# A change to a kernel

A Trainium2 kernel in raw Bass. Each change is traced through the code before it is run; then its result is given, and at the end why.

## The inputs

From the reference program:

~~~python
D_MODEL = 2048
BATCH = 1
SEQ = 256
DEPTH = 1
HY_WIDTH = D_MODEL // 2
HY_ORDER = 2
FILT_EMB = 33
FILT_BANDS = (FILT_EMB - 1) // 2
FILT_HIDDEN = 64
MIN_DECAY = math.log(1e-2) / 1.5
MAX_DECAY = math.log(1e-2) / 0.3
SG_CHUNK = 128
SG_GROUPS = 8
SG_WIDTH = D_MODEL // 2
SG_HEAD_DIM = SG_WIDTH // SG_GROUPS
N_HY_COLS = 3 * HY_WIDTH
N_SG_COLS = 2 * SG_WIDTH
N_GATE_COLS = 2 * D_MODEL
N_IN = N_HY_COLS + N_SG_COLS + N_GATE_COLS
N_EXPERT_GROUPS = 4
EXPERTS_PER_GROUP = 4
N_EXPERTS = N_EXPERT_GROUPS * EXPERTS_PER_GROUP
TOP_K_INNER = 2
D_EXPERT = D_MODEL // 4
EPS = 1e-6
kernel_name = 'hybrid_hyena_sgu_hmoe_encoder'
~~~

The reference program's inputs, by name, type and shape:

~~~text
x: float32 [1, 256, 2048]
g_mix: float32 [1, 2048]
w_in: float32 [1, 2048, 9216]
b_in: float32 [1, 9216]
conv_w: float32 [1, 3, 3072]
conv_b: float32 [1, 3072]
filt_w1: float32 [1, 33, 64]
filt_b1: float32 [1, 64]
filt_w2: float32 [1, 64, 64]
filt_b2: float32 [1, 64]
filt_w3: float32 [1, 64, 4096]
filt_freq: float32 [1, 64]
hy_skip: float32 [1, 2, 1024]
sg_ln_g: float32 [1, 1024]
sg_ln_b: float32 [1, 1024]
sg_w: float32 [1, 8, 128, 128]
sg_b: float32 [1, 8, 128]
w_hy_out: float32 [1, 1024, 2048]
w_sg_out: float32 [1, 1024, 2048]
w_out: float32 [1, 2048, 2048]
g_ffn: float32 [1, 2048]
w_rg: float32 [1, 2048, 4]
b_rg: float32 [1, 4]
w_re: float32 [1, 4, 2048, 4]
b_re: float32 [1, 4, 4]
w_gate: float32 [1, 16, 2048, 512]
w_up: float32 [1, 16, 2048, 512]
w_down: float32 [1, 16, 512, 2048]
g_final: float32 [2048]
~~~

## The kernel

This version passes the check below. Parts that the changes do not touch are left out, as marked.

~~~python
import math
from contextlib import ExitStack
import concourse.bass as bass
from concourse import mybir
F32 = mybir.dt.float32
F32R = mybir.dt.float32r
I32 = mybir.dt.int32
ACT = mybir.ActivationFunctionType
ALU = mybir.AluOpType
AX = mybir.AxisListType.X
P = 128
L = 256
TB = L // P
D = 2048
KD = D // P
W = D // 2
CT = W // P
N = 512
# ... lines 19 to 25 left out
CAP = 128
EPS = 1e-6
CONSTS = 10
UK = 2
# ... lines 30 to 39 left out
def build(nc, x, w_in, w_hy_out, w_sg_out, w_out, w_gate, w_up, w_down, b_in, filt_w3, hy_skip,
# ... lines 41 to 44 left out
    with ctx:
# ... lines 46 to 49 left out
        def region(name, words, *layouts):
            made = []
            for layout in layouts:
                with ExitStack() as sub:
                    made.append([sub.enter_context(nc.sbuf_tensor(n, s, d)) for n, s, d in layout])
            sb(name, [P, words])
            return made
# ... lines 57 to 64 left out
        ident = sb("ident", [P, P])
        before = sb("before", [P, P])
# ... lines 67 to 70 left out
        conv_w = sb("conv_w", [P, 3 * CT, 3])
        conv_b = sb("conv_b", [P, 3 * CT])
        b_hy = sb("b_hy", [P, 3 * CT])
        g_mix = sb("g_mix", [P, KD])
        fvec = sb("fvec", [P, 4])
        sgb = sb("sgb", [P, CT])
# ... lines 77 to 82 left out
        (x_tok,), (prod_y, k_resp), (zt, zpad), (x2_tok,) = region(
            "region_x", TB * D,
            [("x_tok", [P, TB, D], F32)],
            [("prod_y", [P, 4, N], F32), ("k_resp", [P, 4, N], F32)],
            [("zt", [P, TB, N], F32), ("zpad", [P, 4, L + 2], F32)],
            [("x2_tok", [P, TB, D], F32)])
        (z_all, v_tok), (_, yhy_hi, yhy_lo), (gf_row, h_t), moe = region(
            "region_z", 4 * CT * L,
            [("z_all", [P, 3, CT * L], F32), ("v_tok", [P, TB, W], F32)],
            [("skip_v", [P, CT * L], F32), ("yhy_hi", [P, CT * L], F32R), ("yhy_lo", [P, CT * L], F32R)],
            [("gf_row", [P, D], F32), ("h_t", [P, KD, L], F32)],
            [("sil", [P, N], F32), ("prod", [P, N], F32), ("perm", [P, TB, CAP], F32),
             ("perm_t", [P, TB * CAP], F32R), ("skip_m", [P, 2 * L], F32),
# ... lines 96 to 105 stand in the diff
            [("gl_row", [P, D], F32)])
        filt_a, filt_b, filt_c, w1s, w2s, zp = filt_mem
        vt = z_all[:, 0]
        a2 = sb("a2", [P, 2, L])
        sig = sb("sig", [P, TB, N])
        oh = sb("oh", [P, 12, TB, 4])
        posi = sb("posi", [P, 9, TB])
        comb = sb("comb", [P, TB, 4])
        combg = sb("combg", [P, 4])
        lesel = sb("lesel", [P, TB, 16])
        logits = sb("logits", [P, TB, 20])
        rounds = sb("rounds", [P, 1], I32)
        bank = ctx.enter_context(nc.psum_tensor("bank", [P, 8, N], F32))
        ld = [sem(f"weights_loaded_{i}") for i in range(RAW)]
        hi_done, lo_done, unit_done = sem("hi_done"), sem("lo_done"), sem("unit_done")
        x_in = [sem(f"x_in_{c}") for c in range(D // N)]
        bias_in = [sem("bias_in_0"), sem("bias_in_1")]
        S = {n: sem(n) for n in (
# ... lines 124 to 134 stand in the diff
            def __init__(self, eng, s):
                self.eng, self.s, self.base, self.k = eng, s, 0, 0
            def link(self, ins):
                ins.then_inc(self.s, 1)
                self.k += 1
                self.eng.wait_ge(self.s, self.base + self.k)
            def enter(self, base):
                self.base, self.k = base, 0
        feat_hi_k = feat_hi[:].rearrange("p (k t) -> p k t", k=KD)
        feat_lo_k = feat_lo[:].rearrange("p (k t) -> p k t", k=KD)
        mid_hi_k = mid_hi[:].rearrange("p (k t) -> p k t", k=CT)
        mid_lo_k = mid_lo[:].rearrange("p (k t) -> p k t", k=CT)
        yhy_hi_k = yhy_hi[:].rearrange("p (k t) -> p k t", k=CT)
        yhy_lo_k = yhy_lo[:].rearrange("p (k t) -> p k t", k=CT)
# ... lines 149 to 151 left out
        vt_c = vt.rearrange("p (c t) -> p c t", c=CT)
        z_flat = z_all[:].rearrange("p r n -> p (r n)")
# ... lines 154 to 157 left out
        def _(sp):
            def load(idx8, u, src):
# ... lines 160 to 162 left out
                sp.dma_start(raw[:, u % RAW], src).then_inc(ld[u % RAW], 16)
# ... lines 164 to 169 left out
            def bias_chunk(k, col):
                sp.dma_start(bias[:, k], b_in[0:1, bass.ds(col, N)].partition_broadcast(P)).then_inc(bias_in[k], 16)
            for c in range(4):
                if c >= 2:
                    sp.wait_ge(S["biased"], c - 1)
# ... lines 175 to 183 left out
            def gate_turns(p8, col, proj, biased):
                with sp.Fori(1, 3) as o:
                    for h in range(2):
                        sp.wait_ge(S["biased"], 2 * o + (biased + h - 3))
                        at = sp.snap((2 * o + h) * N)
# ... lines 189 to 195 left out
            sp.wait_ge(S["ot_ready"], 5)
            for b in range(TB):
                sp.dma_start(x2_tok[:, b], x[0, b * P:(b + 1) * P]).then_inc(S["x_again"], 16)
# ... lines 199 to 201 left out
            def expert(i8, pos, e, kinds):
                for kind in kinds:
                    if kind in "gu":
                        w = (w_gate if kind == "g" else w_up)[0]
                        for u in range(8):
                            src = w[bass.ds(e, 1), u * UK * P:(u + 1) * UK * P, :].rearrange(
# ... lines 208 to 210 left out
                    else:
                        for c in range(4):
                            for u in range(2):
                                src = w_down[0][bass.ds(e, 1), u * UK * P:(u + 1) * UK * P,
# ... lines 215 to 236 left out
        def _(pool):
            pool.memset(minus_half[:], -0.5).then_inc(S["half_in"], 1)
            pool.wait_ge(S["half_in"], 1)
            for n in range(4):
                pool.wait_ge(S["var_ready"], n + 1)
                pool.tensor_tensor(rstd[:, n], var[:, n], minus_half[:], ALU.pow).then_inc(S["rstd_ready"], 1)
        @block.scalar
        def _(act):
            order = Order(act, S["act_order"])
            def split_hi(i8, u, nxt=None):
# ... lines 247 to 250 left out
                nc.scalar.activation(w_hi[:, u % SPLIT], raw[:, u % RAW], ACT.Copy).then_inc(hi_done, 1)
# ... lines 252 to 256 left out
            act.dma_start(ident[:], ident_in).then_inc(S["ident_ready"], 16)
            act.dma_start(g_mix[:], g_mix_c).then_inc(S["g_mix_in"], 16)
            def filter_load():
                for dst, src in ((fvec, filt_vec), (w1s, filt_w1[0]), (w2s, filt_w2), (zp, zpos)):
                    act.dma_start(dst[:], src).then_inc(S["filt_in"], 16)
            def consts_load():
                for dst, src in ((conv_w, conv_w_c), (conv_b, conv_b_c), (b_hy, b_hy_c), (sgb, sg_b_t),
                                 (before, before_in), (ones, ones_in), (slots, slots_in), (rank, rank_in),
                                 (wr, w_router), (brt, b_router.partition_broadcast(P))):
                    act.dma_start(dst[:], src).then_inc(S["consts_in"], 16)
            def x_evac(q):
                act.wait_ge(S["x_t"], q + 1)
                for j in range(2):
                    k = 2 * q + j
                    ins = nc.scalar.activation(feat_hi_k[:, k], bank[:, 4 + q % 4, j * L:(j + 1) * L], ACT.Copy,
                                               scale=g_mix[:, k:k + 1])
                    ins.then_inc(S["x_hi"], 1)
# ... lines 274 to 276 left out
            def gelu(c):
                act.wait_ge(S["biased"], c + 1)
                nc.scalar.activation(wide_t[:, 0:2, bass.ds(c * N, N)], wide_t[:, 0:2, bass.ds(c * N, N)],
                                     ACT.Gelu).then_inc(S["gelu_done"], 1)
            def filter_sine(n, dst):
                act.wait_ge(S["f_arg"], n)
                nc.scalar.activation(dst, filt_c[0:HID if n == 1 else P], ACT.Sin).then_inc(S["f_sin"], 1)
            def z_evac(c, parity):
                act.wait_ge(unit_done, 8 * (B8 + c) + 8)
                for b in range(TB):
                    ins = nc.scalar.activation(zt[:, b], pair(parity)[:, b], ACT.Copy, scale=rstd[:, 0, b:b + 1])
                ins.then_inc(S["zt_ready"], 1)
            def z_bias(c):
# ... lines 290 to 293 left out
                for j in range(4):
                    ins = nc.scalar.activation(zpad[:, j, 1:L + 1], bank[:, 4 + j // 2, (j % 2) * L:(j % 2 + 1) * L],
                                               ACT.Identity, bias=b_hy[:, bass.ds(4 * c + j, 1)])
                ins.then_inc(S["zpad_ready"], 1)
            def mix_evac_hi():
                act.wait_ge(S["ysg_t"], 1)
                for q in range(4):
                    nc.scalar.activation(mid_hi[:, q * N:(q + 1) * N], bank[:, 4 + q], ACT.Copy).then_inc(S["ysg_hi"], 1)
            def ln_load():
                act.wait_ge(S["a2_ready"], 1)
                act.dma_start(lng[:], ln_g.partition_broadcast(P)).then_inc(S["sg_in"], 16)
                act.dma_start(lnb[:], ln_b.partition_broadcast(P)).then_inc(S["sg_in"], 16)
                act.dma_start(sgw[:], sg_w_t).then_inc(S["sg_in"], 16)
            def table_load():
                act.wait_ge(S["mix_done"], 1)
                act.dma_start(dft_f[:], dft).then_inc(S["tables_in"], 16)
                act.dma_start(dft_i[:], idft).then_inc(S["tables_in"], 16)
            act.wait_ge(S["g_mix_in"], 16)
            x_evac(0)
            splits(A8, 0, 52, {
# ... lines 314 to 316 left out
                18: [lambda: filter_sine(2, a2[:, 0])], 22: [ln_load], 20: [lambda: gelu(1)], 28: [lambda: gelu(2)],
# ... lines 318 to 324 left out
            def h3_load(o, h):
                w3v = filt_w3[0].rearrange("h (d o n) -> d h o n", d=2, o=2)
                for d in range(2):
                    act.dma_start(w3s[d * HID:(d + 1) * HID, :],
                                  w3v[d, :, bass.ds(o, 1), h * N:(h + 1) * N].rearrange("h o n -> h (o n)")
                                  ).then_inc(S[f"h3_in_{h}"], 16)
                act.dma_start(dec[:], decay[:, :, h * N:(h + 1) * N]).then_inc(S[f"h3_in_{h}"], 16)
                act.dma_start(hp_skip[:], hy_skip[0, bass.ds(o, 1), h * N:(h + 1) * N]).then_inc(S[f"h3_in_{h}"], 16)
            def v_evac(o):
                for q in range(4):
                    act.wait_ge(S["v_t"], 4 * o + q + 1)
# ... lines 336 to 346 stand in the diff
            def next_h3(s, o, h):
                act.wait_ge(S["hsd_ready"], s + 1)
                h3_load(o, h)
# ... lines 350 to 363 stand in the diff
                act.wait_ge(S["m_t"], n + 1)
                for q in range(2):
                    ins = nc.scalar.activation(dst[:, q * N:(q + 1) * N], bank[:, 4 + q], ACT.Copy)
# ... lines 367 to 375 stand in the diff
            act.dma_start(gl_row[:], g_final.partition_broadcast(P)).then_inc(S["gl_in"], 16)
            m_evac(2, feat_hi[:, 2 * N:4 * N])
            def square(c):
                act.wait_ge(S["x_mid"], c + 1)
                for b in range(TB):
                    nc.scalar.activation(sig[:, b], x2_tok[:, b, c * N:(c + 1) * N], ACT.Square,
                                         accum_out=stat[:, 48 + 4 * b + c:49 + 4 * b + c]).then_inc(S["sumsq2"], 1)
            def h_evac(c):
                act.wait_ge(S["h_tr"], c + 1)
                nc.scalar.activation(h_t[:, 4 * c:4 * c + 2].rearrange("p k t -> p (k t)"), bank[:, 4],
                                     ACT.Copy).then_inc(S["h_ev_act"], 1)
            hooks = {4: [lambda: m_evac(3, feat_hi[:, 6 * N:8 * N])]}
            for c in range(3):
                hooks[8 * c + 12] = [lambda c=c: square(c)]
                hooks[8 * c + 15] = [lambda c=c: h_evac(c)]
            splits(E8, 4, 32, hooks)
            square(3)
            h_evac(3)
            act.wait_ge(S["rstd_ready"], 3)
            act.wait_ge(S["h_tr"], 4)
            for b in range(TB):
                nc.scalar.activation(wide_t[:, b], wide_t[:, b], ACT.Copy,
                                     scale=rstd[:, 2, b:b + 1]).then_inc(S["h_norm"], 1)
            act.wait_ge(S["r_mm"], 1)
            nc.scalar.activation(perm_t[:, 0:P], ident[:], ACT.Copy, scale=0.0)
            nc.scalar.activation(perm_t[:, P:2 * P], ident[:], ACT.Copy, scale=0.0).then_inc(S["perm_t_s"], 1)
# ... lines 402 to 405 left out
            def gather_evac(n, q, src):
                act.wait_ge(S["ga_mm"], 4 * n + q + 1)
                nc.scalar.activation(mid_hi[:, q * N:(q + 1) * N], bank[:, src], ACT.Copy).then_inc(S["ga_hi"], 1)
            def y_evac(q):
                nc.scalar.activation(y_hi[:, q * N:(q + 1) * N], bank[:, 4 + q], ACT.Copy).then_inc(S["yg_hi"], 1)
# ... lines 411 to 415 left out
            def group(i8, i):
# ... lines 417 to 423 left out
                def perm_evac():
                    act.wait_ge(S["perm_tr"], i + 1)
                    act.wait_ge(S["sc_mm"], 8 * i + 8)
                    nc.scalar.activation(perm_t[:], bank[:, 3, 0:L], ACT.Copy).then_inc(S["perm_t_s"], 1)
# ... lines 428 to 434 left out
                def act_split_hi(e):
# ... lines 436 to 438 left out
                    nc.scalar.activation(act_hi[:, e % 2], bank[:, 2], ACT.Copy).then_inc(S["act_hi_s"], 1)
# ... lines 440 to 462 left out
        def _(dve):
# ... lines 464 to 466 left out
            def splits(i8, lo_, hi_, hooks={}):
                for u in range(lo_, hi_):
                    dve.wait_ge(hi_done, 8 * i8 + u + 1)
                    V.tensor_tensor(w_lo[:, u % SPLIT], raw[:, u % RAW], w_hi[:, u % SPLIT],
                                    ALU.subtract).then_inc(lo_done, 1)
                    for f in hooks.get(u, ()):
                        f()
            def mean_square(n, src):
                V.tensor_scalar(var[:, n], src, 1.0 / D, EPS, ALU.mult, ALU.add).then_inc(S["var_ready"], 1)
            def x_evac(q):
                dve.wait_ge(S["x_hi"], 2 * q + 2)
                for j in range(2):
                    k = 2 * q + j
                    V.scalar_tensor_tensor(feat_lo_k[:, k], bank[:, 4 + q % 4, j * L:(j + 1) * L], g_mix[:, k:k + 1],
                                           feat_hi_k[:, k], ALU.mult, ALU.subtract).then_inc(S["x_lo"], 1)
# ... lines 482 to 493 left out
            def filter_sign():
                dve.wait_ge(S["f_sin"], 2)
                V.tensor_scalar(a2[:, 1], a2[:, 0], fvec[:, 3:4], None, ALU.mult).then_inc(S["a2_ready"], 1)
            def sg_add(c, par):
                dve.wait_ge(unit_done, 8 * (A8 + c) + 8)
                dve.wait_ge(bias_in[par], 16 * (c // 2 + 1))
                dve.wait_ge(S["rstd_ready"], 1)
                for b in range(TB):
                    ins = V.scalar_tensor_tensor(wide_t[:, b, c * N:(c + 1) * N], pair(par)[:, b],
                                                 rstd[:, 0, b:b + 1], bias[:, par], ALU.mult, ALU.add)
                ins.then_inc(S["biased"], 1)
            moments = stat[:, 8:12].rearrange("p (b m) -> p b m", m=2)
            def ln_moments():
# ... lines 507 to 511 left out
                V.tensor_scalar(var[:, 1], moments[:, :, 1], EPS, None, ALU.add).then_inc(S["var_ready"], 1)
            def layer_norm(b):
# ... lines 514 to 518 left out
                V.tensor_tensor(v, v, lnb[:], ALU.add).then_inc(S["ln_done"], 1)
            oh_flat = oh[:].rearrange("p a b c -> p (a b c)")
            def mix():
                dve.wait_ge(S["mix_done"], 1)
                for g in range(8):
                    V.scalar_tensor_tensor(wide_t[:, :, g * P:(g + 1) * P],
# ... lines 525 to 527 left out
                                           ALU.add, ALU.mult).then_inc(S["ysg"], 1)
            def mix_evac_lo():
                for q in range(4):
                    dve.wait_ge(S["ysg_hi"], q + 1)
                    V.tensor_tensor(mid_lo[:, q * N:(q + 1) * N], bank[:, 4 + q], mid_hi[:, q * N:(q + 1) * N],
                                    ALU.subtract).then_inc(S["ysg_lo"], 1)
            def conv(c):
                dve.wait_ge(S["zpad_ready"], c + 1)
                dve.wait_ge(S["consts_in"], 16 * CONSTS)
                dst = z_flat[:, bass.ds(c * 4 * L, 4 * L)].rearrange("p (j t) -> p j t", j=4)
                w = conv_w[:, bass.ds(4 * c, 4), :]
                cb = conv_b[:, bass.ds(4 * c, 4)]
                for tap in range(3):
                    for j in range(4):
                        z = zpad[:, j, tap:tap + L]
                        if tap == 0:
                            ins = V.tensor_scalar(dst[:, j], z, w[:, j, 0:1], cb[:, j:j + 1], ALU.mult, ALU.add)
                        else:
                            ins = V.scalar_tensor_tensor(dst[:, j], z, w[:, j, tap:tap + 1], dst[:, j],
                                                         ALU.mult, ALU.add)
                    if tap < 2:
                        link(ins)
                ins.then_inc(S["conv_done"], 1)
# ... lines 551 to 562 left out
            splits(A8, 0, 52, hooks)
            k0 = order.base + order.k
            with dve.Fori(1, 3) as h:
                order.enter(k0 + 4 * (h - 1))
                for p in range(2):
                    splits(B8 + 2 * h + p, 4, 12, {6: [lambda: conv(2 * h + p - 1)]})
                assert order.k == 4
            order.enter(k0 + 8)
# ... lines 571 to 576 stand in the diff
                dve.wait_ge(S[f"h3_in_{h}"], 64 * o + 64)
# ... lines 578 to 601 stand in the diff
                    ins = V.scalar_tensor_tensor(sig[:, b], bank[:, b], rstd[:, 0, b:b + 1], bias[:, par],
                                                 ALU.mult, ALU.add)
                ins.then_inc(S["biased"], 1)
            def merge(n, chunk, add):
                dve.wait_ge(S["sig_ready"], n + 1)
                dst = wide_t[:, :, bass.ds(chunk * N, N)]
                if add:
                    link(V.tensor_tensor(sig[:], bank[:, 2:4], sig[:], ALU.mult))
                    V.tensor_tensor(dst, dst, sig[:], ALU.add).then_inc(S["merged_ready"], 1)
                else:
                    V.tensor_tensor(dst, bank[:, 2:4], sig[:], ALU.mult).then_inc(S["merged_ready"], 1)
            def gate_done(i8, u):
                dve.wait_ge(unit_done, 8 * i8 + u)
            def turn(i8, n0, t0, o, add, extra):
                hooks = {}
                def g0():
                    gate_done(i8, 8)
                    gate_add(n0, 0, t0)
                def p0():
                    gate_done(i8, 12)
                    merge(n0, 2 * o, add)
# ... lines 623 to 631 stand in the diff
                hooks[27] = [p1]
                for u, fs in extra.items():
# ... lines 634 to 649 stand in the diff
            V.tensor_tensor(yhy_lo[:], vt, yhy_hi[:], ALU.subtract).then_inc(S["yhy_lo_s"], 1)
            def m_evac(n, hi, lo):
                dve.wait_ge(S["m_hi"], n + 1)
                for q in range(2):
                    ins = V.tensor_tensor(lo[:, q * N:(q + 1) * N], bank[:, 4 + q], hi[:, q * N:(q + 1) * N],
                                          ALU.subtract)
                ins.then_inc(S["m_lo"], 1)
            for o in range(2):
# ... lines 658 to 660 left out
            def residual(c):
                dve.wait_ge(unit_done, 8 * (E8 + c) + 8)
                if c == 0:
                    dve.wait_ge(S["x_again"], 16 * TB)
                    dve.wait_ge(S["gf_in"], 16)
                cols = slice(c * N, (c + 1) * N)
                dst = x2_tok[:, :, cols]
                V.tensor_tensor(dst, bank[:, 2 * (c % 2):2 * (c % 2) + 2], dst, ALU.add).then_inc(S["x_mid"], 1)
                dve.wait_ge(S["x_mid"], c + 1)
                for b in range(TB):
                    ins = V.tensor_tensor(wide_t[:, b, cols], x2_tok[:, b, cols], gf_row[:, cols], ALU.mult)
                ins.then_inc(S["h_ready"], 1)
            def h_evac(c):
                dve.wait_ge(S["h_tr"], c + 1)
                V.tensor_copy(h_t[:, 4 * c + 2:4 * c + 4].rearrange("p k t -> p (k t)"), bank[:, 5]
                              ).then_inc(S["h_ev_dve"], 1)
# ... lines 677 to 689 left out
            for b in range(TB):
                ins = V.scalar_tensor_tensor(logits[:, b], bank[:, 6 + b, 0:20], rstd[:, 2, b:b + 1], brt[:, b],
# ... lines 692 to 705 left out
            def make_perm(i):
                pv = posi[:, bass.ds(i, 1), :].rearrange("p i b -> p (i b)")
                for b in range(TB):
                    ins = V.tensor_scalar(perm[:, b], slots[:], pv[:, b:b + 1], None, ALU.is_equal)
                ins.then_inc(S["perm_ready"], 1)
# ... lines 711 to 714 left out
            dve.sem_inc(S["r_log"], 1)
            dve.sem_inc(S["oh_ready"], 1)
# ... lines 717 to 724 left out
            dve.sem_inc(S["r_m12"], 1)
# ... lines 726 to 749 left out
            dve.sem_inc(S["route_ready"], 1)
            def gather_evac(n, q, src):
                dve.wait_ge(S["ga_hi"], 4 * n + q + 1)
                V.tensor_tensor(mid_lo[:, q * N:(q + 1) * N], bank[:, src], mid_hi[:, q * N:(q + 1) * N],
                                ALU.subtract).then_inc(S["ga_lo"], 1)
# ... lines 755 to 758 left out
            def scatter_add(n, s, src):
                dve.wait_ge(S["sc_mm"], 8 * n + s + 1)
                dst = x2_tok[:, s % 2, (s // 2) * N:(s // 2 + 1) * N]
# ... lines 762 to 815 left out
            dve.sem_inc(S["moe_done"], 1)
# ... lines 817 to 819 left out
            for b in range(TB):
                V.scalar_tensor_tensor(wide_t[:, b], x2_tok[:, b], rstd[:, 3, b:b + 1], gl_row[:],
                                       ALU.mult, ALU.mult).then_inc(S["y_out"], 1)
        @block.tensor
        def _(pe):
            mm = nc.tensor.matmul
            def gemm(i8, u0, n, lhs, acc, hooks={}, rows=TB, start=True, stop=True, k0=0, kend=None):
                hi, lo = lhs
                for u in range(n):
                    pe.wait_ge(lo_done, 8 * i8 + u0 + u + 1)
                    s = (u0 + u) % SPLIT
                    for j in range(UK):
                        k = k0 + UK * u + j
                        first, last_k = start and u == 0 and j == 0, stop and u == n - 1 and j == UK - 1
                        for b in range(rows):
# ... lines 835 to 837 left out
                            last = mm(acc[b], lo[:, k, cols], w_hi[:, s, j], start=False, stop=last_k)
                    last.then_inc(unit_done, 1)
# ... lines 840 to 847 left out
            def x_transpose(q):
# ... lines 849 to 852 left out
                for j in range(2):
                    for b in range(TB):
                        k = 2 * q + j
                        last = nc.tensor.transpose(bank[:, 4 + q % 4, j * L + b * P:j * L + (b + 1) * P],
                                                   x_tok[:, b, k * P:(k + 1) * P], ident[:])
                last.then_inc(S["x_t"], 1)
            def filter_first():
                pe.wait_ge(S["filt_in"], 64)
                mm(bank[0:HID, 4, 0:L], w1s[:], zp[:], start=True, stop=True).then_inc(S["f_mm"], 1)
            def filter_second():
                pe.wait_ge(S["f_sin"], 1)
                mm(bank[:, 4, 0:L], w2s[:], filt_a[0:HID], start=True, stop=True).then_inc(S["f_mm"], 1)
            pe.wait_ge(S["ident_ready"], 16)
# ... lines 866 to 872 left out
            for c in range(2, 4):
                pe.wait_ge(S["biased"], c - 1)
                gemm(A8 + c, 0, 8, feat, acc(c % 2))
            def sgu_mix():
                pe.wait_ge(S["ln_done"], TB)
                pe.wait_ge(S["zpad_ready"], 1)
                pe.wait_ge(S["f_arg"], 2)
                for g in range(8):
                    last = mm(bank[:, 4 + g // 2, (g % 2) * L:(g % 2 + 1) * L].rearrange("p (b k) -> p b k", b=TB),
                              sgw[:, g], wide_t[:, :, W + g * P:W + (g + 1) * P], start=True, stop=True)
                last.then_inc(S["mix_done"], 1)
            def sgu_transpose():
                pe.wait_ge(S["ysg"], 8)
                for k in range(CT):
                    for b in range(TB):
                        last = nc.tensor.transpose(bank[:, 4 + k // 2, (k % 2) * L + b * P:(k % 2) * L + (b + 1) * P],
                                                   wide_t[:, b, k * P:(k + 1) * P], ident[:])
                last.then_inc(S["ysg_t"], 1)
            def z_transpose(c):
# ... lines 892 to 897 left out
                for j in range(4):
                    for b in range(TB):
                        last = nc.tensor.transpose(bank[:, 4 + j // 2, (j % 2) * L + b * P:(j % 2) * L + (b + 1) * P],
                                                   zt[:, b, j * P:(j + 1) * P], ident[:])
                last.then_inc(S["z_t"], 1)
            pe.wait_ge(S["biased"], 3)
            gemm(B8, 0, 8, feat, acc(0), {})
            pe.wait_ge(S["biased"], 4)
            gemm(B8 + 1, 0, 8, feat, acc(1), {1: [lambda: z_transpose(0)], 4: [sgu_mix]})
            sgu_transpose()
            with pe.Fori(1, 3) as h:
                for p in range(2):
                    pe.wait_ge(S["zt_ready"], 2 * h + p - 1)
                    gemm(B8 + 2 * h + p, 0, 8, feat, acc(p), {2: [lambda: z_transpose(2 * h + p - 1)]})
            z_transpose(5)
            def v_transpose(o):
                pe.wait_ge(S["ot_ready"], 2 * o + 1)
                for q in range(4):
# ... lines 916 to 922 stand in the diff
                if h == 0:
                    pe.wait_ge(S["vtok_ready"], 4 * o + 4)
                else:
# ... lines 926 to 938 stand in the diff
                pe.wait_ge(S["tables_in"], 32)
                transform([prod_y[:, 0], prod_y[:, 1]], [prod_y[:, 2], prod_y[:, 3]]).then_inc(S["k_mm"], 1)
            def spectrum(s, h):
                pe.wait_ge(S["k_ready"], s + 1)
# ... lines 943 to 953 stand in the diff
                gemm(i8, 0, 8, feat, acc(0), hooks)
                pe.wait_ge(S["merged_ready"], n0 + 1)
                gemm(i8, 8, 4, proj, acc(1), hooks)
                pe.wait_ge(S["biased"], n0 + 5)
                gemm(i8, 12, 8, feat, acc(0), hooks)
                pe.wait_ge(S["merged_ready"], n0 + 2)
                gemm(i8, 20, 4, proj, acc(1), hooks)
            pe.wait_ge(S["zt_ready"], 6)
            pe.wait_ge(S["ysg_lo"], 4)
# ... lines 963 to 975 stand in the diff
                if not static_le(n, 0):
                    pe.wait_ge(S["m_lo"], n)
                for j in range(4):
                    for b in range(TB):
                        last = nc.tensor.transpose(bank[:, 4 + j // 2, (j % 2) * L + b * P:(j % 2) * L + (b + 1) * P],
                                                   wide_t[:, b, chunk * N + j * P:chunk * N + (j + 1) * P], ident[:])
                last.then_inc(S["m_t"], 1)
            def m_first(o):
                pe.wait_ge(S["merged_ready"], 4 + 2 * o + 2)
# ... lines 985 to 988 left out
            def h_transpose(c):
# ... lines 990 to 993 left out
                for j in range(4):
                    for b in range(TB):
                        k = 4 * c + j
                        last = nc.tensor.transpose(bank[:, 4 + j // 2, (j % 2) * L + b * P:(j % 2) * L + (b + 1) * P],
                                                   wide_t[:, b, k * P:(k + 1) * P], ident[:])
                last.then_inc(S["h_tr"], 1)
            def router(c):
# ... lines 1001 to 1003 left out
                for b in range(TB):
                    for k in range(4 * c, 4 * c + 4):
                        last = mm(bank[:, 6 + b, 0:20], h_t[:, k, b * P:(b + 1) * P], wr[:, k],
                                  start=k == 0, stop=k == KD - 1)
                return last
# ... lines 1009 to 1013 left out
            def m_last():
                pe.wait_ge(S["merged_ready"], 9)
                m_transpose(3, 3)
            hooks[1] = [m_last]
            for c in range(4):
                if c >= 2:
                    pe.wait_ge(S["x_mid"], c - 1)
                for q, (lhs, k0) in enumerate(((mid, 0), (feat, 4), (mid, 4), (feat, 12))):
                    if c == 0:
                        pe.wait_ge(S["m_lo"], (1, 3, 2, 4)[q])
                    if c < 2 and q == 0:
                        pe.wait_ge(S["merged_ready"], 8 + c)
                    gemm(E8, 8 * c + 2 * q, 2, lhs, acc(c % 2), hooks, start=q == 0, stop=q == 3, k0=k0)
            router(2)
            h_transpose(3)
            router(3).then_inc(S["r_mm"], 1)
            pe.wait_ge(S["oh_ready"], 1)
            mm(bank[:, 2, 32:36], before[:], oh[:, 2, 0], start=True, stop=True)
            mm(bank[:, 3, 32:36], ones[:], oh[:, 2, 0], start=True, stop=False)
            mm(bank[:, 3, 32:36], before[:], oh[:, 2, 1], start=False, stop=True)
            mm(bank[:, 2, 64:68], ones[:], oh[:, 2, 0], start=True, stop=False)
            mm(bank[:, 2, 64:68], ones[:], oh[:, 2, 1], start=False, stop=True).then_inc(S["pos_mm"], 1)
            def gather(n, q, dst):
                for kk in range(4):
                    k = 4 * q + kk
                    for b in range(TB):
                        last = mm(bank[:, dst, kk * CAP:(kk + 1) * CAP], wide_t[:, b, k * P:(k + 1) * P], perm[:, b],
                                  start=b == 0, stop=b == TB - 1)
                last.then_inc(S["ga_mm"], 1)
            def comb_gather(n):
                pe.wait_ge(S["perm_ready"], n + 1)
                for b in range(TB):
                    last = mm(bank[:, 2, 0:4], perm[:, b], comb[:, b], start=b == 0, stop=b == TB - 1)
                last.then_inc(S["comb_mm"], 1)
            def scatter(s, dst):
                b, q = s % 2, s // 2
                mm(bank[:, dst], perm_t[:, b * P:(b + 1) * P], y_hi[:, q * N:(q + 1) * N], start=True, stop=False)
                mm(bank[:, dst], perm_t[:, b * P:(b + 1) * P], y_lo[:, q * N:(q + 1) * N], start=False,
                   stop=True).then_inc(S["sc_mm"], 1)
            pe.wait_ge(S["perm_ready"], 1)
            pe.wait_ge(S["h_norm"], TB)
# ... lines 1055 to 1058 left out
            def group(i8, i):
# ... lines 1060 to 1067 left out
                def act_transpose(e):
# ... lines 1069 to 1075 left out
                    for k in range(4):
                        last = nc.tensor.transpose(bank[:, 2, k * P:(k + 1) * P], prod[:, k * P:(k + 1) * P], ident[:])
                    last.then_inc(S["act_t"], 1)
# ... lines 1079 to 1091 left out
                def perm_transpose():
                    pe.wait_ge(S["sc_add"], 8 * i + 8)
                    for b in range(TB):
                        last = nc.tensor.transpose(bank[:, 3, b * P:(b + 1) * P], perm[:, b], ident[:])
                    last.then_inc(S["perm_tr"], 1)
# ... lines 1097 to 1132 left out
                scatter(s, s % 4)
def tables():
    import numpy as np
    f32 = np.float32
    t = np.linspace(0.0, 1.0, L, dtype=f32)[:, None]
    bands = np.linspace(1e-4, (EMB - 1) // 2 - 1, (EMB - 1) // 2, dtype=f32)
    w = (f32(2.0 * math.pi / L) * np.arange(L, dtype=f32))[:, None]
    z = np.concatenate([t, np.cos(bands * w), -np.sin(bands * w)], axis=-1).astype(f32)
# ... lines 1141 to 1153 stand in the diff
        "slots_in": np.ascontiguousarray(np.broadcast_to(np.arange(CAP, dtype=f32), (P, CAP))),
        "rank_in": np.ascontiguousarray(np.broadcast_to(np.arange(4, 0, -1, dtype=f32), (P, TB, 4))),
    }
def kernel(**inputs):
    import numpy as np
    import concourse.bacc as bacc
    from concourse.bass_utils import run_bass_kernel_spmd as run
    a = {k: np.asarray(v) for k, v in inputs.items()}
    def cols(v, order=None):
        m = v.reshape(-1, P).T
        return m if order is None else m[:, order]
    vfirst = list(range(2 * CT, 3 * CT)) + list(range(2 * CT))
    laid = {n: a[n] for n in ("x", "w_in", "w_hy_out", "w_sg_out", "w_out", "w_gate", "w_up", "w_down", "b_in",
                              "filt_w3", "hy_skip")}
    laid.update(
        ln_g=a["sg_ln_g"], ln_b=a["sg_ln_b"], g_ffn=a["g_ffn"], g_final=a["g_final"][None],
        b_router=np.tile(np.concatenate([a["b_rg"][0], a["b_re"][0].reshape(-1)])[None], (1, TB)).reshape(1, TB, 20),
        g_mix_c=cols(a["g_mix"][0]),
        conv_w_c=np.stack([cols(a["conv_w"][0, j], vfirst) for j in range(3)], axis=-1),
        conv_b_c=cols(a["conv_b"][0], vfirst),
        b_hy_c=cols(a["b_in"][0, :3 * W], vfirst),
        filt_w1=a["filt_w1"],
        filt_w2=np.concatenate([a["filt_w2"][0]] * 2, axis=1),
        filt_vec=np.stack([np.tile(a["filt_freq"][0], 2), np.tile(a["filt_b1"][0], 2), np.tile(a["filt_b2"][0], 2),
                           np.repeat(np.array([1.0, -1.0], np.float32), HID)], axis=1),
# ... lines 1179 to 1193 left out
~~~

## The check

Each version is built for the chip and then run in the instruction-level simulator with its race detector on. The run must end, and the outputs must be finite and agree with the reference within bounds. A version can fail by a data race, a semaphore race, a deadlock, NaN or inf, wrong values, a read of memory that it has not written, or a refusal by the build. The simulator fills memory that was never written with NaN and refuses most reads of bytes that still belong to an earlier tile.

## Change 1, to the kernel above

~~~diff
--- before.py
+++ after.py
@@ -96,10 +96,10 @@
              ("y_hi", [P, D], F32R), ("y_lo", [P, D], F32R),
              ("act_hi", [P, 2, N], F32R), ("act_lo", [P, 2, N], F32R)])
         sil, prod, perm, perm_t, _, y_hi, y_lo, act_hi, act_lo = moe
-        (dft_f, dft_i, dec, w3s, hp_skip), (lng, lnb, sgw), filt_mem, (gl_row,) = region(
+        (dft_f, dft_i, dec, w3s, hp_skip, odd), (lng, lnb, sgw), filt_mem, (gl_row,) = region(
             "region_t", 8 * N,
-            [("dft_f", [P, TB, N], F32), ("dft_i", [P, 4, L], F32), ("dec", [P, TB, N], F32), ("w3s", [P, N], F32),
-             ("hp_skip", [1, N], F32)],
+            [("dft_f", [P, 2, L], F32), ("dft_i", [P, 4, P], F32), ("dec", [P, 2, N], F32), ("w3s", [P, N], F32),
+             ("hp_skip", [1, N], F32), ("odd", [P, 2, N], F32)],
             [("lng", [P, W], F32), ("lnb", [P, W], F32), ("sgw", [P, 8, P], F32)],
             [("filt_a", [P, L], F32), ("filt_b", [P, L], F32), ("filt_c", [P, L], F32), ("w1s", [EMB, HID], F32),
              ("w2s", [HID, P], F32), ("zp", [EMB, L], F32)],
@@ -124,11 +124,11 @@
             "a2_ready", "act_hi_s", "act_lo_s", "act_order", "act_t", "biased", "comb_mm", "combg_s", "consts_in",
             "conv_done", "dve_order", "f_arg", "f_mm", "f_sin", "filt_in", "filt_mm", "ga_hi", "ga_lo", "ga_mm",
             "gelu_done", "gf_in", "gl_in", "h3_in_0", "h3_in_1", "h_ev_act", "h_ev_dve", "h_ready", "h_tr",
-            "h_norm", "half_in", "hsd_ready", "inv_mm", "k_mm", "k_ready", "ln_done", "m_hi", "m_lo", "m_t", "merged_ready",
+            "h_norm", "half_in", "hsd_ready", "inv_mm", "k_mm", "k_odd", "k_ready", "ln_done", "m_hi", "m_lo", "m_t", "merged_ready",
             "mix_done", "moe_done", "oh_ready", "ot_ready", "out_done", "perm_ready", "perm_t_s",
             "perm_tr", "pos_mm", "prod_done", "r_exp", "r_exp2", "r_log", "r_m12", "r_mm", "route_ready",
             "rstd_ready", "sc_add", "sc_mm", "sg_in", "sig_ready", "silu_done", "sumsq", "sumsq2", "sumsq3",
-            "ident_ready", "g_mix_in", "tables_in", "u_mm", "v_t", "var_ready", "vtok_ready", "x_again", "x_mid", "x_hi",
+            "ident_ready", "g_mix_in", "tables_in", "u_mm", "u_odd", "v_t", "var_ready", "vtok_ready", "x_again", "x_mid", "x_hi",
             "x_lo", "x_t", "y_out", "y_ready", "yg_hi", "yg_lo", "yhy_hi_s", "yhy_lo_s", "ysg", "ysg_hi", "ysg_lo",
             "ysg_t", "z_t", "zpad_ready", "zt_ready")}
         class Order:
@@ -336,11 +336,16 @@
                     c, b = 4 * (q // 2), q % 2
                     nc.scalar.activation(v_tok[:, b, c * P:(c + 4) * P], bank[:, 4 + q], ACT.Copy
                                          ).then_inc(S["vtok_ready"], 1)
-            def k_evac(s):
-                act.wait_ge(S["k_mm"], s + 1)
-                for q in range(2):
-                    ins = nc.scalar.activation(k_resp[:, 2 * q:2 * q + 2], bank[:, 4 + 2 * q:6 + 2 * q], ACT.Copy)
-                ins.then_inc(S["k_ready"], 1)
+            def odd_evac(s, mm_s, free, free_count, done):
+                act.wait_ge(S[mm_s], s + 1)
+                act.wait_ge(S[free], free_count)
+                for f in range(2):
+                    ins = nc.scalar.activation(odd[:, f], bank[:, 5 + 2 * f], ACT.Copy)
+                ins.then_inc(S[done], 1)
+            def k_odd(s):
+                odd_evac(s, "k_mm", "y_ready", s + 1, "k_odd")
+            def u_odd(s):
+                odd_evac(s, "u_mm", "k_ready", s + 1, "u_odd")
             def sigmoid(n):
                 act.wait_ge(S["biased"], n + 5)
                 nc.scalar.activation(sig[:], sig[:], ACT.Sigmoid).then_inc(S["sig_ready"], 1)
@@ -350,14 +355,14 @@
             h3_load(0, 0)
             with act.Fori(0, 2) as o:
                 splits(C8 + 3 * o, 4, 28, {
-                    5: [lambda: v_evac(o)],
-                    8: [lambda: next_h3(2 * o, o, 1)],
-                    9: [lambda: k_evac(2 * o)],
-                    11: [lambda: sigmoid(2 * o)],
-                    20: [lambda: k_evac(2 * o + 1)],
-                    23: [lambda: sigmoid(2 * o + 1)]})
-                act.wait_ge(S["hsd_ready"], 2 * o + 2)
-                h3_load(1, 0)
+                    4: [lambda: v_evac(o)],
+                    7: [lambda: k_odd(2 * o), lambda: next_h3(2 * o, o, 1)],
+                    9: [lambda: u_odd(2 * o)],
+                    12: [lambda: sigmoid(2 * o)],
+                    18: [lambda: k_odd(2 * o + 1)],
+                    19: [lambda: next_h3(2 * o + 1, 1, 0)],
+                    20: [lambda: u_odd(2 * o + 1)],
+                    24: [lambda: sigmoid(2 * o + 1)]})
             act.wait_ge(S["ot_ready"], 5)
             nc.scalar.activation(yhy_hi[:], vt, ACT.Copy).then_inc(S["yhy_hi_s"], 1)
             def m_evac(n, dst):
@@ -367,9 +372,9 @@
                 ins.then_inc(S["m_hi"], 1)
             for o in range(2):
                 splits(D8 + 3 * o, 4, 28, {
-                    11: [lambda: sigmoid(4 + 2 * o)],
+                    12: [lambda: sigmoid(4 + 2 * o)],
                     19: [lambda: m_evac(o, mid_hi[:, o * 2 * N:(o + 1) * 2 * N])],
-                    23: [lambda: sigmoid(4 + 2 * o + 1)]})
+                    24: [lambda: sigmoid(4 + 2 * o + 1)]})
             act.wait_ge(S["yhy_lo_s"], 1)
             act.dma_start(gf_row[:], g_ffn.partition_broadcast(P)).then_inc(S["gf_in"], 16)
             act.wait_ge(S["h3_in_0"], 192)
@@ -571,6 +576,7 @@
             conv(5)
             dve.wait_ge(S["conv_done"], 6)
             dve.sem_inc(S["ot_ready"], 1)
+            dve.sem_inc(S["y_ready"], 1)
             dve.sem_inc(S["merged_ready"], 1)
             def h_evac(s, o, h):
                 dve.wait_ge(S["filt_mm"], s + 1)
@@ -578,24 +584,48 @@
                 link(V.tensor_tensor(prod_y[:, 0:2], bank[:, 4:6], dec[:], ALU.mult))
                 link(V.tensor_tensor(prod_y[0:1, 0], prod_y[0:1, 0], hp_skip[:], ALU.add))
                 V.tensor_tensor(prod_y[:, 2:4], bank[:, 6:8], dec[:], ALU.mult).then_inc(S["hsd_ready"], 1)
-            def products(s):
+            def response_sums(s):
+                dve.wait_ge(S["k_mm"], s + 1)
+                dve.wait_ge(S["k_odd"], s + 1)
+                for f in range(2):
+                    even = bank[:, 4 + 2 * f]
+                    V.tensor_tensor(k_resp[:, 2 * f], even, odd[:, f], ALU.add)
+                    if f == 0:
+                        V.tensor_tensor(k_resp[:, 1], even, odd[:, 0], ALU.subtract)
+                    else:
+                        V.tensor_tensor(k_resp[:, 3], odd[:, 1], even, ALU.subtract).then_inc(S["k_ready"], 1)
+            def spectrum_sums(s):
                 dve.wait_ge(S["u_mm"], s + 1)
-                dve.wait_ge(S["k_ready"], s + 1)
-                uc, us = bank[:, 4:6], bank[:, 6:8]
-                kc, ks = k_resp[:, 0:2], k_resp[:, 2:4]
-                link(V.tensor_tensor(prod_y[:, 0:2], uc, kc, ALU.mult))
-                link(V.tensor_tensor(sig[:], us, ks, ALU.mult))
-                link(V.tensor_tensor(prod_y[:, 0:2], prod_y[:, 0:2], sig[:], ALU.subtract))
-                link(V.tensor_tensor(prod_y[:, 2:4], uc, ks, ALU.mult))
-                link(V.tensor_tensor(sig[:], us, kc, ALU.mult))
-                V.tensor_tensor(prod_y[:, 2:4], prod_y[:, 2:4], sig[:], ALU.add).then_inc(S["y_ready"], 1)
-                dve.wait_ge(S["y_ready"], s + 1)
+                dve.wait_ge(S["u_odd"], s + 1)
+                V.tensor_tensor(bank[:, 5], bank[:, 4], odd[:, 0], ALU.subtract)
+                V.tensor_tensor(bank[:, 4], bank[:, 4], odd[:, 0], ALU.add)
+                V.tensor_tensor(bank[:, 7], odd[:, 1], bank[:, 6], ALU.subtract)
+                link(V.tensor_tensor(bank[:, 6], bank[:, 6], odd[:, 1], ALU.add))
+            uc, us = bank[:, 4:6], bank[:, 6:8]
+            kc, ks = k_resp[:, 0:2], k_resp[:, 2:4]
+            yc, ys = prod_y[:, 0:2], prod_y[:, 2:4]
+            def products_cos(s):
+                link(V.tensor_tensor(yc, uc, kc, ALU.mult))
+                link(V.tensor_tensor(odd[:], us, ks, ALU.mult))
+                link(V.tensor_tensor(yc, yc, odd[:], ALU.subtract))
+            def products_sin(s):
+                link(V.tensor_tensor(ys, uc, ks, ALU.mult))
+                link(V.tensor_tensor(odd[:], us, kc, ALU.mult))
+                link(V.tensor_tensor(ys, ys, odd[:], ALU.add))
+            def product_sums(s):
+                V.tensor_tensor(k_resp[:, 0], yc[:, 0], yc[:, 1], ALU.add)
+                V.tensor_tensor(k_resp[:, 1], yc[:, 0], yc[:, 1], ALU.subtract)
+                V.tensor_tensor(k_resp[:, 2], ys[:, 0], ys[:, 1], ALU.subtract)
+                V.tensor_tensor(k_resp[:, 3], ys[:, 0], ys[:, 1], ALU.add).then_inc(S["y_ready"], 1)
             def ot(s, o, h):
                 dve.wait_ge(S["inv_mm"], s + 1)
-                dst = z_flat[:, h * 4 * L:(h + 1) * 4 * L]
-                src = bank[:, 4:6].rearrange("p b n -> p (b n)")
-                V.tensor_tensor(dst, src, z_flat[:, bass.ds(o * CT * L + (CT + 4 * h) * L, 4 * L)],
-                                ALU.mult).then_inc(S["ot_ready"], 1)
+                src = bank[:, 4:6].rearrange("p b (j two t) -> p (b j) two t", j=2, two=2)
+                dst = z_flat[:, h * 4 * L:(h + 1) * 4 * L].rearrange("p (j t two) -> p j two t", j=4, two=2)
+                x_o = z_flat[:, bass.ds(o * CT * L + (CT + 4 * h) * L, 4 * L)].rearrange(
+                    "p (j t two) -> p j two t", j=4, two=2)
+                for par in range(2):
+                    ins = V.tensor_tensor(dst[:, :, par], src[:, :, par], x_o[:, :, par], ALU.mult)
+                ins.then_inc(S["ot_ready"], 1)
             def gate_add(n, par, turn):
                 dve.wait_ge(bias_in[par], 16 * (turn + 3))
                 for b in range(TB):
@@ -623,9 +653,9 @@
                 def g1():
                     gate_done(i8, 20)
                     gate_add(n0 + 1, 1, t0)
-                hooks[11] = [g0]
+                hooks[12] = [g0]
                 hooks[15] = [p0]
-                hooks[23] = [g1]
+                hooks[24] = [g1]
                 def p1():
                     gate_done(i8, 24)
                     merge(n0 + 1, 2 * o + 1, add)
@@ -634,16 +664,24 @@
                     hooks[u] = fs + hooks.get(u, [])
                 splits(i8, 4, 28, hooks)
             k0 = order.base + order.k
-            per = 2 * (2 + 5)
+            per = 2 * (2 + 1 + 6)
             with dve.Fori(0, 2) as o:
                 order.enter(k0 + per * o)
                 turn(C8 + 3 * o, 2 * o, o, o, False, {
-                    7: [lambda: h_evac(2 * o, o, 0)],
-                    11: [lambda: products(2 * o)],
-                    16: [lambda: ot(2 * o, o, 0)],
-                    18: [lambda: h_evac(2 * o + 1, o, 1)],
-                    22: [lambda: products(2 * o + 1)],
-                    26: [lambda: ot(2 * o + 1, o, 1)]})
+                    5: [lambda: h_evac(2 * o, o, 0)],
+                    7: [lambda: response_sums(2 * o)],
+                    9: [lambda: spectrum_sums(2 * o)],
+                    10: [lambda: products_cos(2 * o)],
+                    11: [lambda: products_sin(2 * o)],
+                    13: [lambda: product_sums(2 * o)],
+                    15: [lambda: ot(2 * o, o, 0)],
+                    16: [lambda: h_evac(2 * o + 1, o, 1)],
+                    18: [lambda: response_sums(2 * o + 1)],
+                    20: [lambda: spectrum_sums(2 * o + 1)],
+                    21: [lambda: products_cos(2 * o + 1)],
+                    22: [lambda: products_sin(2 * o + 1)],
+                    23: [lambda: product_sums(2 * o + 1)],
+                    25: [lambda: ot(2 * o + 1, o, 1)]})
                 assert order.k == per, order.k
             order.enter(k0 + 2 * per)
             dve.wait_ge(S["yhy_hi_s"], 1)
@@ -916,7 +954,7 @@
                     c, b = 4 * (q // 2), q % 2
                     for j in range(4):
                         last = nc.tensor.transpose(bank[:, 4 + q, j * P:(j + 1) * P],
-                                                   vt_c[:, c + j, b * P:(b + 1) * P], ident[:])
+                                                   vt_c[:, c + j, b::2], ident[:])
                     last.then_inc(S["v_t"], 1)
             def filt(s, o, h):
                 pe.wait_ge(S["h3_in_%d" % h], 64 * o + 64)
@@ -926,13 +964,12 @@
                     pe.wait_ge(S["ot_ready"], 2 * o + 2)
                 for d in range(2):
                     for b in range(TB):
-                        last = mm(bank[:, 4 + 2 * d + b], a2[:, d, b * P:(b + 1) * P], w3s[:], start=True, stop=True)
+                        last = mm(bank[:, 4 + 2 * d + b], a2[:, d, b::2], w3s[:], start=True, stop=True)
                 last.then_inc(S["filt_mm"], 1)
             def transform(rhs_c, rhs_s):
-                for f in range(4):
-                    rhs = rhs_c if f < 2 else rhs_s
-                    for b in range(TB):
-                        last = mm(bank[:, 4 + f], dft_f[:, b, f * P:(f + 1) * P], rhs[b], start=b == 0, stop=b == TB - 1)
+                for f, rhs in enumerate((rhs_c, rhs_s)):
+                    for b in range(2):
+                        last = mm(bank[:, 4 + 2 * f + b], dft_f[:, b, f * P:(f + 1) * P], rhs[b], start=True, stop=True)
                 return last
             def response(s):
                 pe.wait_ge(S["hsd_ready"], s + 1)
@@ -943,11 +980,13 @@
                 v = [v_tok[:, b, h * N:(h + 1) * N] for b in range(TB)]
                 transform(v, v).then_inc(S["u_mm"], 1)
             def inverse(s):
-                pe.wait_ge(S["y_ready"], s + 1)
+                pe.wait_ge(S["y_ready"], s + 2)
                 for j in range(4):
-                    for f in range(4):
-                        last = mm(bank[:, 4 + j // 2, (j % 2) * L:(j % 2 + 1) * L], prod_y[:, f, j * P:(j + 1) * P],
-                                  dft_i[:, f], start=f == 0, stop=f == 3)
+                    for b in range(2):
+                        at = (j % 2) * L + b * P
+                        for f in range(2):
+                            last = mm(bank[:, 4 + j // 2, at:at + P], k_resp[:, 2 * f + b, j * P:(j + 1) * P],
+                                      dft_i[:, 2 * f + b], start=f == 0, stop=f == 1)
                 last.then_inc(S["inv_mm"], 1)
             def turn(i8, n0, o, proj, hooks):
                 pe.wait_ge(S["biased"], n0 + 4)
@@ -963,13 +1002,13 @@
             with pe.Fori(0, 2) as o:
                 turn(C8 + 3 * o, 2 * o, o, mid, {
                     1: [lambda: v_transpose(o)],
-                    3: [lambda: filt(2 * o, o, 0)],
-                    5: [lambda: response(2 * o)],
-                    7: [lambda: spectrum(2 * o, 0)],
+                    2: [lambda: filt(2 * o, o, 0)],
+                    4: [lambda: response(2 * o)],
+                    6: [lambda: spectrum(2 * o, 0)],
                     12: [lambda: inverse(2 * o)],
-                    14: [lambda: filt(2 * o + 1, o, 1)],
-                    16: [lambda: response(2 * o + 1)],
-                    18: [lambda: spectrum(2 * o + 1, 1)],
+                    13: [lambda: filt(2 * o + 1, o, 1)],
+                    15: [lambda: response(2 * o + 1)],
+                    17: [lambda: spectrum(2 * o + 1, 1)],
                     22: [lambda: inverse(2 * o + 1)]})
             def m_transpose(n, chunk):
                 pe.wait_ge(S["yhy_lo_s"], 1)
@@ -1141,13 +1180,13 @@
     deltas = np.abs(np.linspace(math.log(1e-2) / 1.5, math.log(1e-2) / 0.3, W, dtype=f32))
     decay = np.exp(-t * deltas).astype(f32)
     angle = np.outer(np.arange(L), 2 * np.arange(L) + 1) * (2.0 * math.pi / (4 * L))
-    f = np.concatenate([np.cos(angle), np.sin(angle)], axis=1)
+    f = np.stack([np.cos(angle), np.sin(angle)], axis=1)[:, :, :P].reshape(P, 2, 2, P)
     row = np.arange(P)
     return {
         "zpos": np.ascontiguousarray(z.T),
-        "decay": np.ascontiguousarray(decay.reshape(TB, P, W).transpose(1, 0, 2)),
-        "dft": np.ascontiguousarray(f.astype(f32).reshape(TB, P, 2 * L).transpose(1, 0, 2)),
-        "idft": np.ascontiguousarray((f.T / L).astype(f32).reshape(4, P, L).transpose(1, 0, 2)),
+        "decay": np.ascontiguousarray(decay.reshape(P, 2, W)),
+        "dft": np.ascontiguousarray(f.astype(f32).reshape(P, 2, 2 * P)),
+        "idft": np.ascontiguousarray((f / L).astype(f32).transpose(3, 2, 1, 0).reshape(P, 4, P)),
         "ident_in": np.eye(P, dtype=f32),
         "before_in": (row[:, None] < row[None, :]).astype(f32),
         "ones_in": np.ones((P, P), f32),
~~~

### Trace

1. The hunks, in order.
- region_t: dft_f becomes [P,2,L], dft_i [P,4,P], dec stays 2·N words, and `odd` [P,2,N] is added.
- Semaphores `k_odd` and `u_odd` are added.
- ACT: `k_evac` is replaced by `odd_evac`, which copies banks 5 and 7. C hooks move, and `h3_load(1,0)` moves to hook 19. D sigmoids move 11/23 to 12/24.
- DVE: one initial `y_ready` increment. `products` is split into five functions over `k_resp`, `odd` and banks 4..7. `ot` interleaves parities. Gate hooks move to 12/24, and `per` becomes 18.
- PE: `b::2` slices, a half-size transform, an inverse that reads `k_resp`, `y_ready` at s+2, and moved hooks.
- Host: decay, dft and idft are relaid.

2. Space in region_t, in words: 512+512+1024+512+512+1024 = 4096 = 8·N. The region is exactly full, with no growth. New offsets: dft_f 0, dft_i 512, dec 1024, w3s 2048, hp_skip 2560, odd 3072.

3. Does an alias of region_t collide? dec now covers lnb (1024..2048) and the tail of zp (960..1216); w3s covers the start of sgw. `table_load` waits `mix_done`; `sgu_mix` waits `ln_done` and itself reads sgw. ACT's lines 318 to 324, between that hook and `h3_load(0, 0)`, are left out, but sgw already lay under the old dec and needed the same guard. odd lies past every other layout. gl_row (0..2048) follows `ot_ready` 5, which follows the last inverse, and `h3_in_0` 192, which is three loads of 64. `next_h3(3,1,0)` has waited `hsd_ready` 4, so dec is no longer read.

4. Is the split transform right? With θ = πt(2k+1)/(2L) and k' = 255−k, the angle becomes πt−θ. The cosine is (−1)^t cosθ and the sine is −(−1)^t sinθ. With E and O the sums over even and odd times, C_k = E+O, C_k' = E−O, S_k = E+O, S_k' = O−E. `response_sums` writes exactly these to slots 0,1,2,3. `spectrum_sums` writes bank 5 = bank4−odd0, then bank 4 sum, then bank 7 = odd1−bank6, then bank 6 sum. Each difference reads the even bank before it is overwritten.

5. Inverse: even t needs (Yc0+Yc1)cos + (Ys0−Ys1)sin; odd t needs (Yc0−Yc1)cos + (Ys0+Ys1)sin. `product_sums` puts these in slots 0,2 and 1,3, which is index 2f+b. The idft array, `[p,b,f,k]` transposed (3,2,1,0), is [k,f,b,p] and reshapes to 2f+b. dft is [p,b,(f k)], matching `f * P`. Scaling by 1/L is retained.

6. Time order: `a2[:, d, b::2]` and `vt_c[..., b::2]` put time 2p+b on partition p. `decay.reshape(P, 2, W)` agrees. hp_skip is still added at p=0, b=0, time 0. In `ot`, the source offset (j%2)·256+b·128 matches "(j two t)", and b,j merge with step 256 over four blocks. The destination is "(j t two)", time 2t+par. Both parities are written before the increment on the second.

7. PSUM groups in the inverse: could start flags on quarter banks erase sums? Each pair f=0,1 runs to completion before the next `start`. By the Trainium skill's PSUM page, `first_mm` clears bits but not data, so completed columns stay. The transform uses one start+stop matmul of 512 columns per bank.

8. Operand rules: the PSUM page allows a VectorE instruction one tensor input in PSUM and requires 4-byte writes. bank4 with odd, uc with kc, and us with ks each have one PSUM input, all fp32. SBUF inputs start at partition 0. ACT reads only PSUM in `odd_evac`.

9. Is `odd` raced? `k_odd(0)` needs `y_ready` 1, the initial increment. `k_odd(1)` needs 2, after `product_sums(0)`; `k_odd(3)` needs 4. The linked `products_sin` ends the last odd read before each. `u_odd(s)` needs `k_ready` s+1, carried by the last response read. DVE rewrites odd in `products_cos` after the link closing `spectrum_sums`. That link sits on the fourth operation, and the queue is strict FIFO, so it covers the earlier three.

10. Is `k_resp` raced? Inverse(s) waits `y_ready` s+2: 2 for s=0 and 5 for s=3, counting the initial one. Response(s+1) writes only after `ot(s)` waited `inv_mm`. `product_sums` overwrites after linked product reads. First writes at word 2048 meet zpad's tail, already read under `conv_done` 6. The x2_tok load waits `ot_ready` 5, after the final inverse.

11. Are banks 4..7 raced? PE response follows `hsd_ready`, after both h_evac reads. ACT reads 5,7; DVE reads 4,6 only after `k_odd`. Spectrum follows `k_ready`, which follows both. DVE's in-place PSUM writes follow `u_odd`; inverse follows `y_ready`. filt(h=1) follows `ot_ready` 2o+2, and v_transpose `ot_ready` 2o+1. For v_tok, `v_evac(1)` is behind ACT's wait on `u_mm` 2. prod_y is rewritten only after `k_mm`.

12. Do the moved hooks deadlock? Splits run four units ahead; SPLIT itself is left out. With four slots, DVE hook u needs PE unit u−4.
- First half: PE 2 needs ACT 4 (unit 0); PE 4 needs DVE 5 (unit 1); PE 6 needs DVE/ACT 7 (unit 3); ACT/DVE 9 need PE 6; PE 12 needs DVE 13 (unit 9) and g0 at 12 (unit 8).
- Second half: PE 13 needs ot at 15 (unit 11); PE 15 needs DVE 16 (unit 12); PE 17 needs 18 (unit 14); PE 22 needs 23 (unit 19); ot at 25 needs unit 21; g1 at 24 needs unit 20, which needs p0 at 15.
- At 15, `fs + hooks.get` puts ot before p0, so PE 13 is freed first; p0 needs twelve finished units.

All are behind the waiting point. Turn o=1 repeats this: v_transpose at unit 25 needs ot at 25, reachable after unit 21.

13. Counts: links are 2 in h_evac, 1 in the sums and 6 in the products, so 9 per half and 18 per turn, equal to `per`. `h3_in_0` gets 64,128,192; its waits at 64 and 128 hold. sig is no longer product scratch, so g0 at 12 before `product_sums` at 13 does no harm. D's ACT and DVE hooks move together.

14. Table shapes: dft [128,2,256], idft [128,4,128] and decay slices [128,2,512] equal their tiles.

15. The riskiest access is ACT's rewrite of `odd` beside DVE's scratch use; `act.wait_ge(S[free], free_count)` closes it in both uses. No fault was found in counts, algebra, or ordering. The remaining risk is in unprinted gemm and split lines. The forecast is a pass.

Verdict before the run: it passes the check (chance of passing: 88 in 100).

### Result

The version failed with a data race.

~~~text
PsumBankConflict: PSUM bank conflict (core 0): PE WRITE(bank) and the earlier DVE READ(bank) both use PSUM bank 0, partitions 0-31, and nothing orders them: the earlier instruction is DVE instruction #436 and engine PE is only synchronized with DVE instructions through #435.
Prior Instruction I-5305 : DVE TensorScalarPtr wait:S[bias_in_1]>=96 out=[dt.float32@sig_set:[[1024, 128], [1, 512]]] in=[dt.float32@bank_set:[[4096, 128], [1, 512]], dt.float32@rstd_set:[[8, 128], [1, 1]], dt.float32@bias_set+512:[[1024, 128], [1, 512]]] op0=AluOpType.mult reverse0=False op1=AluOpType.add reverse1=False apply_transpose=False is_tensor_scalar_addr=False is_scalar_tensor_tensor=True is_tensor_tensor_scan=False negate_second_output=False 
Current Instruction I-8785 :  PE Matmult wait:S[lo_done]>=177 out=[dt.float32@bank_set:[[4096, 128], [1, 512]]] in=[dt.float32r@w_hi_set:[[4096, 128], [1, 512]], dt.float32r@mid_hi_set:[[2048, 128], [1, 128]]] start_tensor_calc=True stop_tensor_calc=False tile_size=(128, 128) tile_position=(0, 0) 
~~~

## Trying a fix

PE's matmul at `lo_done` >= 177 overwrites bank 0 while DVE's `gate_add` read, #436, is unordered. `bias_in_1` >= 96 means `turn` 3, `par` 1: gate 7 of the second D turn. Its turn base is E8-3, so 177 = 8*E8+1 is both E unit 0's wait and the increment of split u=24. With `g1` at 23 that increment followed the read; the change's `hooks[24] = [g1]` puts the read after it. `merged_ready` 8 covers only merge 6; merge 7 gives 9. Four `sg_add` and eight gate increments make `biased` 12, so PE must wait for 12 before E. Moving `g1` back would undo the schedule. Every gate gemm inside a turn already waits on `biased`, including across turns; E alone does not.

~~~diff
--- before.py
+++ after.py
@@ -1055,4 +1055,5 @@
                 m_transpose(3, 3)
             hooks[1] = [m_last]
+            pe.wait_ge(S["biased"], 12)
             for c in range(4):
                 if c >= 2:
~~~

The twelfth `biased` increment rides on gate 7's second read, and DVE's queue order covers the first, so E's write to banks 0 and 1 follows both. No deadlock is expected: `g1` needs only D unit 20 finished, and split 24 needs slots that D units free before E. No count or space changes. The remaining risk is a fault in later unprinted lines that the first one hid. Chance of passing: 89 in 100.

The patched version passed the check.

The run confirms that PE's missing wait was the fault, with no later fault showing; the patched version was not run on a chip. The patch cures it and keeps `g1` at 24. Waiting for `biased` 12 gives up at most a write of bank 0 while DVE still reads bank 1. Moving `g1` back to 23 would have taken back only that hook's move, not the whole schedule. The forecast's "`g1` needs only D unit 20 finished" is wrong: `bias_in_1` is awaited too. The turn base "E8-3" and freed split slots rest on left-out lines.

## Why change 1 failed

The rule comes from the PSUM page and the message: two engines on one bank and the same 32-partition quadrant need an order between them, and a semaphore covers only what precedes its increment. Before the change, `g1` ran at hook 23, ahead of the unit 24 subtract on the in-order DVE queue, so `lo_done` covered the read by accident of place. On a chip too, if unit 24's weights come late, PE can be past unit 23 and write banks that DVE is still reading: PSUM_COLLISION or a wrong gate value (not run).

The trace in hindsight. Step 13 passed the cause with "D's ACT and DVE hooks move together". That compares ACT with DVE and never asks which PE wait had relied on the old place. Step 12 followed `g1` at 24 for deadlock only, within C turns. Step 11 covered banks 4 to 7, and no step visited banks 0 and 1 at the D-to-E boundary.

The printed code shows the gap. `turn` on PE guards acc(0) with `biased` at n0 + 4 and n0 + 5, but before its first write the E loop waits, besides `lo_done`, only for `m_lo` 1 and `merged_ready` 8, and neither count covers gate 7. The waits that do follow merge 7, such as `merged_ready` 9 in `m_last`, come after that write.

Step 15's "No fault was found in counts, algebra, or ordering" is false as to ordering. Its remark that the remaining risk lay in unprinted lines was also wrong: the ordering fault is in printed ones.

To carry over. When an access moves from before a semaphore increment to after it, list every consumer of that increment, across the phase boundary too. Check whether one relied on it to cover the moved read or write, and whether another wait still covers it.
